# A change to a kernel

A Trainium2 kernel in raw Bass. Each change is traced through the code before it is run; then its result is given, and at the end why.

## The inputs

From the reference program:

~~~python
D_MODEL = 1024
BATCH = 1
SEQ = 512
DEPTH = 2
N_MIXERS = 2
PLE_DIM = 256
ATT_HEADS = 16
ATT_HEAD_DIM = 64
ATT_WIDTH = ATT_HEADS * ATT_HEAD_DIM
QUERY_BLOCK = 128
REC_HEADS = 8
REC_KEY_DIM = 128
REC_VAL_DIM = 128
REC_WIDTH = REC_HEADS * REC_KEY_DIM
REC_VWIDTH = REC_HEADS * REC_VAL_DIM
CHUNK = 64
N_ATT_LAYERS = (DEPTH + 1) // 2
N_REC_LAYERS = DEPTH // 2
EPS = 1e-6
DEPTH_2 = 1
GRID_W = 64
F32 = jnp.float32
HY_WIDTH = D_MODEL // 4
NA_HEAD_DIM = 64
NA_WIDTH = D_MODEL // 2
NA_HEADS = NA_WIDTH // NA_HEAD_DIM
POOL_WIDTH = D_MODEL // 4
POOL_WINDOWS = (2, 4, 8, 16)
POOL_GROUPS = len(POOL_WINDOWS)
POOL_GROUP_DIM = POOL_WIDTH // POOL_GROUPS
IN_WIDTH = 3 * HY_WIDTH + 3 * NA_WIDTH + POOL_WIDTH
SHORT_CONV = 3
FILTER_EMB = 33
FILTER_BANDS = (FILTER_EMB - 1) // 2
FILTER_HIDDEN = 64
DECAY_FAST = 0.3
DECAY_SLOW = 1.5
DECAY_TARGET = 1e-2
NA_KH_MAX = 8
NA_KW = 16
N_EXPERTS = 16
EC_CAPACITY = 2
EXPERT_FF = 2 * D_MODEL
_drawn_inputs = setup_inputs
def setup_inputs(seed=0):
    out = dict(first_inputs(seed))
    for name, value in second_inputs(seed + 1).items():
        if name != "x":
            out[name + "_2"] = value
    return out
def setup_inputs(seed=0):
    import zlib
    import numpy as np
    out = dict(_drawn_inputs(seed))
    spreads = {}
    factors = {'norm1_g_2': 3.758,
     'hy_short_b_2': 5.734,
     'hy_f_b1_2': 7.269,
     'hy_f_b2_2': 6.978,
     'hy_f_freq_2': 8.0,
     'na_rpb_2': 8.0,
     'mix_norm_g_2': 5.281,
     'norm2_g_2': 6.831,
     'final_g_2': 2.952}
    for name, (base, spread) in spreads.items():
        noise = np.random.default_rng([zlib.crc32(name.encode()), seed]).standard_normal(out[name].shape)
        drawn = base * np.exp(spread * noise) if base else spread * noise
        out[name] = __import__('jax').numpy.asarray(drawn.astype(out[name].dtype))
    for name, factor in factors.items():
        out[name] = (out[name] * factor).astype(out[name].dtype)
    return out
~~~

## The kernel

This version passes the check below. Parts that the changes do not touch are left out, as marked.

~~~python
from contextlib import ExitStack
import numpy as np
import concourse.bass as bass
from concourse import mybir
F32 = mybir.dt.float32
I32 = mybir.dt.int32
ALU = mybir.AluOpType
ACT = mybir.ActivationFunctionType
AX = mybir.AxisListType.X
P = 128
T = 512
TT = T // P
D = 1024
KT = D // P
# ... lines 15 to 20 left out
RPB_ROWS, RPB_COLS = 15, 31
NE = 16
CAP = 64
# ... lines 24 to 26 left out
MOE_BANKS = 4
# ... lines 28 to 32 left out
def constants():
    ident = np.eye(P, dtype=np.float32)
    causal = np.zeros((P, T), np.float32)
# ... lines 36 to 45 left out
    slots = np.broadcast_to(np.arange(1, CAP + 1, dtype=np.float32), (P, CAP))
    slot = (np.arange(P) % CAP + 1).astype(np.float32)[:, None]
    table = np.concatenate([ident, causal, reset, window, slots, slot], axis=1)
    masks = np.zeros((P, LEVELS, 2, P // 2), np.int32)
    for level in range(LEVELS):
        half = 1 << level
        t = np.arange(P // 2)
        for odd in range(2):
            s = P - 1 - r if odd else r
            left = (s // half) % 2 == 0
# ... lines 56 to 78 left out
class Ledger:
# ... lines 80 to 84 left out
        self.total = {"act": 0, "dve": 0}
# ... lines 86 to 89 left out
    def bank(self, name):
        return self.banks[self.index[name] % len(self.banks)]
    def nth(self, name):
        return self.index[name] + 1
    def drained(self, name):
        return self.drain_sem[self.reader[name]], self.rank[name]
    def reused(self, name):
        return self.index[name] >= len(self.banks)
    def freed(self, name):
        return self.drained(self.jobs[self.index[name] - len(self.banks)][0])
# ... lines 100 to 121 left out
def psum_jobs():
    def rows(name, first, second):
        yield (*name, 0), first
        yield (*name, 1), second
# ... lines 126 to 185 left out
        for part in "abcd":
# ... lines 187 to 231 left out
    def out2(i, half):
        for g in (0, 2, 1):
            yield ("out2", i, half, g), "dve"
# ... lines 235 to 237 left out
        for part in "bcd":
# ... lines 239 to 244 left out
        for part in range(2):
# ... lines 246 to 249 left out
        for part in range(2):
# ... lines 251 to 263 left out
        if m < NH // 2:
            yield from scores(m)
        yield ("o2", m - 1), "dve"
# ... lines 267 to 281 stand in the diff
LOOSE = 6
EXPERT_SLABS = [(kind, e, r) for kind, e in EXPERT_ORDER for r in range(8 if kind == "up" else 4)
                if (kind, e, r) not in (("up", 0, LOOSE), ("down", 1, 3))]
# ... lines 285 to 289 left out
def moe_jobs():
    def gathered(q):
        for half in range(2):
# ... lines 293 to 297 left out
                yield ("add", q, i, half), "dve"
    yield ("xs", 0, 0), "dve"
# ... lines 300 to 305 stand in the diff
                if q >= 1:
                    yield from added(q - 1)
                    yield ("where", q), "dve"
            if e % 2 == 1 and q + 1 < PAIRS:
                yield from gathered(q + 1)
            if e == 1:
                yield ("where", 0), "dve"
# ... lines 313 to 316 left out
    yield ("y", NE - 2), "act"
    for half in range(2):
        yield ("y", NE - 1, half), "act"
        yield from added(PAIRS - 1, (half,))
def two_blocks(nc, a, out):
    ctx = ExitStack()
    with ctx:
        def sb(name, cols, dt=F32, rows=P):
            return ctx.enter_context(nc.sbuf_tensor(name, [rows, cols], dt))
        def sem(name):
            return ctx.enter_context(nc.semaphore(name))
        arena = sb("arena", 49152)
        def cut(off, *dims, rows=P):
            n = int(np.prod(dims))
            v = arena[0:rows, off:off + n]
            if len(dims) == 2:
                return v.rearrange("p (a b) -> p a b", a=dims[0])
            if len(dims) == 3:
                return v.rearrange("p (a b c) -> p a b c", a=dims[0], b=dims[1])
            return v
        H = cut(0, TT, D)
# ... lines 338 to 395 left out
        pt2 = [18176, 18176 + 1024]
        mixT2 = cut(8192, KT, T)
# ... lines 398 to 404 stand in the diff
        hT = [cut(41984 if e == NE - 1 else 43008, 16, CAP) for e in range(NE)]
        sil = [cut(44032 + 512 * n, 512) for n in range(2)]
        hrow = cut(45056, 4, 512)
        ohp = cut(47104, TT, P)
        yrow, ohT = cut(47616, D), cut(48640, T)
        rows_out, last_junk = cut(32768, TT, D), cut(44032, 512)
        WIN = 80
        tab = sb("tab", P + T + T + WIN + CAP + 1)
        hT[NE - 2] = tab[:, P:P + 1024].rearrange("p (a b) -> p a b", a=16)
        ident, causal, reset = tab[:, 0:P], tab[:, P:P + T], tab[:, P + T:P + 2 * T]
        window, slots = tab[:, P + 2 * T:P + 2 * T + WIN], tab[:, P + 2 * T + WIN:P + 2 * T + WIN + CAP]
        slot_of = tab[:, P + 2 * T + WIN + CAP:P + 2 * T + WIN + CAP + 1]
# ... lines 417 to 434 left out
        aff = small[:, 96:160]
        pos = small[:, 284:348]
        rmax, rsumr = small[:, 224:228], small[:, 228:232]
        top8 = small[0:NE, 232:240]
        mean, root = small[:, 240:252], small[:, 252:264]
# ... lines 440 to 445 stand in the diff
        fpar = sb("fpar", 3)
        row = sb("row", D)
        poolw = sb("poolw", 2 * P)
        fw = sb("fw", 64 + 64)
        banks = [ctx.enter_context(nc.psum_tensor(f"bank{n}", [P, T], F32)) for n in range(8)]
        filled, by_act, by_dve = sem("filled"), sem("drained_act"), sem("drained_dve")
        led = Ledger(list(psum_jobs()), banks, by_act, by_dve)
        nth, drained = led.nth, led.drained
# ... lines 454 to 456 left out
        mean_set, root_set, half_set = sem("tile_mean_set"), sem("tile_root_set"), sem("minus_half_set")
# ... lines 458 to 462 left out
        def slab(name, src, kt, n, at, after, follows=None):
            if follows is None:
                slabs[name] = (src, kt, n, at, after, sem("_".join(str(x) for x in ("loaded", *name))))
# ... lines 466 to 473 left out
        def half_slabs(tag, w, places, after, c0=0, follows=None):
# ... lines 475 to 551 left out
        def need_slab(pe, name):
            _, kt, n, at, _, _ = slabs[name]
# ... lines 554 to 558 left out
        moe_filled, moe_act, moe_dve = sem("moe_filled"), sem("moe_drained_act"), sem("moe_drained_dve")
        moe = Ledger(list(moe_jobs()), banks[4:4 + MOE_BANKS], moe_act, moe_dve)
        ff_filled, sil_ready, h_ready2 = sem("gate_up_filled"), sem("silu_ready"), sem("hidden_ready")
        picks_ready = sem("picks_ready")
# ... lines 563 to 567 left out
        loop_ready = sem("onehot_ready")
# ... lines 569 to 598 left out
        mix_scaled, stat_added = sem("mix_scaled"), sem("squares_added")
        stat_mean, stat_root = sem("group_mean_set"), sem("group_root_set")
        yh_ready = sem("yh_ready")
# ... lines 602 to 607 stand in the diff
        @block.sync
        def _(sp):
            def load_x(i):
                sp.dma_start(H[:, i, :], a["x"][P * i:P * i + P, :]).then_inc(x_loaded[i], 16)
            load_x(0)
            for name, (src, kt, n, at, after, loaded) in slabs.items():
                if isinstance(after, int):
                    sp.wait_ge(h_done, after)
                elif after is not None:
                    sp.wait_ge(filled, nth(after))
                if name == ("bias",):
                    sp.wait_ge(scratch_written, 32 * NH)
                    for group in range(16):
                        half, r = divmod(group, 8)
                        rows = bass.AP(a["bias_rows"].tensor, 8 * 32 * RPB_ROWS * half + 32 * r,
                                       [[32 * RPB_ROWS, 8], [16 * 32 * RPB_ROWS, NH], [1, 256]])
                        sp.dma_start(raw2[8 * group:8 * group + 8, :, :], rows).then_inc(loaded, 16)
                    continue
                sp.dma_start(cut(at, kt, n), src).then_inc(loaded, 16)
# ... lines 627 to 644 left out
            def slab_free(n):
# ... lines 646 to 654 left out
                else:
                    sp.wait_ge(moe_filled, moe.nth(("y", e)))
            for n in range(len(EXPERT_SLABS)):
# ... lines 658 to 665 left out
                elif n == 4:
                    sp.dma_start(loose_down, a["w_down_2"][1][1536:2048, :].rearrange("(p k) n -> p k n", p=P)).then_inc(down_loaded, 16)
                    sp.wait_ge(filled, nth(("out2", 3, 1, 1)))
                elif n == 7:
# ... lines 670 to 673 left out
                    sp.wait_ge(filled, nth(("router", TT - 1)))
                elif n >= WRING + 4:
                    slab_free(n - WRING)
                shape, src = expert_slab(n)
# ... lines 678 to 681 left out
                elif n < WRING + 4:
                    rows = shape[0] // 2
# ... lines 684 to 701 left out
        def _(pool):
            roots = [0]
            def tile_root(c):
                roots[0] += 1
                pool.wait_ge(mean_set, roots[0])
                pool.tensor_tensor(tile_rstd[:, c:c + 1], tile_mean[:, c:c + 1], minus_half, ALU.pow).then_inc(root_set, 1)
                pool.wait_ge(root_set, roots[0])
# ... lines 709 to 782 left out
            def decayed_levels(h):
# ... lines 784 to 788 left out
                for level in range(LEVELS):
# ... lines 790 to 793 left out
                    left = lambda c: e[:, 0, level, :].rearrange("p (r c n s) -> p r c n s", r=2, c=2, s=half)[:, :, c]
# ... lines 795 to 896 left out
        def _(pe):
            def job_bank(name):
                if led.reused(name):
                    pe.wait_ge(*led.freed(name))
                return led.bank(name)
# ... lines 902 to 1054 left out
            for k in range(KT):
                at = 64 * (k % 2)
# ... lines 1057 to 1247 left out
            def pair_transposes(m):
                for n in range(2):
# ... lines 1250 to 1260 left out
                    pe.transpose(bank[0:64, 3 * P:4 * P], strips[3][:, 128:192], ident).then_inc(filled, 1)
# ... lines 1262 to 1329 left out
            def out_group2(i, half, g, ks):
                w = need_slab(pe, ("out2", half))
                bank = job_bank(("out2", i, half, g))
                for k in ks:
                    mm = pe.matmul(bank[:, :], mixT2[:, k, P * i:P * i + P], w[:, k, :], start=(k == ks[0]), stop=(k == ks[-1]))
                mm.then_inc(filled, 1)
            out_groups = ((0, (0, 1)), (2, (6, 7)), (1, (2, 3, 4, 5)))
            def out_rows2(i, half):
                for g, ks in out_groups:
                    out_group2(i, half, g, ks)
            def rows_turned(i):
                pe.wait_ge(*drained(("out2", i, 1, 1)))
                tile_transposes(("u", 3), i, H[:, i, :])
            def router(i, ks):
                if ks[0] == 0:
                    tile_done(("u", 3), i)
                    if i == 0:
                        pe.wait_ge(router_scaled, 1)
                    if led.reused(("router", i)):
                        pe.wait_ge(*led.freed(("router", i)))
                bank = led.bank(("router", i))
                for k in ks:
                    mm = pe.matmul(bank[:, 0:NE], hnT[:, k, P * i:P * i + P], w_small[:, k, :], start=(k == 0), stop=(k == KT - 1))
                if ks[-1] == KT - 1:
                    mm.then_inc(filled, 1)
# ... lines 1355 to 1357 left out
            out_rows2(0, 0)
            bank = job_bank(("stat",))
            pe.wait_ge(half_set, 3)
            pe.wait_ge(stat_added, 5)
            for i in range(TT):
                for g, (src, inv) in enumerate(((sq_hy, inv_256), (sq_na, inv_512), (sq_pool, inv_256))):
# ... lines 1364 to 1394 stand in the diff
            def expert_weights(n, *shape):
                extra = 1 + (n % WRING < 4 and n >= WRING)
                pe.wait_ge(w_loaded[n % WRING], 16 * (n // WRING + 1 + extra))
                return cut(wring[n % WRING], *shape)
            def moe_bank(name):
                if moe.reused(name):
                    pe.wait_ge(*moe.freed(name))
                return moe.bank(name)
            def gather_blocks(name, first, count):
                rows = H if name[1] < 2 else hn
# ... lines 1405 to 1412 left out
                mm.then_inc(moe_filled, 1)
            def gather_affinities(q):
                bank = moe_bank(("affs", q))
                for n in range(2):
                    e = 2 * q + n
                    for i in range(TT):
                        for part in range(2):
                            mm = pe.matmul(bank[64 * part:64 * part + 64, 2 * n:2 * n + 2], ohp[:, i, CAP * n:CAP * n + CAP],
                                           small[:, 96 + NE * i + e:177 + i:80 - (NE - 1) * i - e], start=(i == 0), stop=(i == TT - 1))
                mm.then_inc(moe_filled, 1)
            def gather(q):
                pe.wait_ge(picks_ready, q + 1)
# ... lines 1425 to 1427 left out
            def scatter(q, halves=(0, 1), tiles=range(TT)):
                pe.wait_ge(*moe.drained(("y", NE - 1, halves[0]) if q == PAIRS - 1 else ("y", 2 * q + 1)))
                pe.wait_ge(*moe.drained(("where", q)))
                for i in tiles:
                    for half in halves:
# ... lines 1433 to 1438 stand in the diff
                    e = 2 * q + n
                    mm = pe.matmul(bank[64 * n:64 * n + 64, :], ident[0:NE, e:e + 1].broadcast_to([NE, 64]), posT,
                                   start=True, stop=True)
                mm.then_inc(moe_filled, 1)
            def down(e):
                bank = moe_bank(("y", e))
                for b in range(4):
                    pe.wait_ge(*moe.drained(("hT", e, b)))
# ... lines 1447 to 1458 left out
                mm.then_inc(moe_filled, 1)
            pe.wait_ge(picks_ready, 1)
            gather_blocks(("xs", 0, 0), 0, 2)
            pe.wait_ge(*moe.drained(("xs", 0, 0)))
            for k in range(KT):
# ... lines 1464 to 1467 left out
                if k == 2:
                    gather_blocks(("xs", 0, 1), 2, 2)
                    gather_affinities(0)
                    pe.wait_ge(*moe.drained(("xs", 0, 1)))
                if k == 3:
# ... lines 1473 to 1478 stand in the diff
                            w = (loose[0][:, 512 * f:512 * f + 512] if part == 0
                                 else loose[1 + f // 2][:, 512 * (f % 2):512 * (f % 2) + 512])
                        else:
                            w = wgu[:, f // 2, part, 512 * (f % 2):512 * (f % 2) + 512] if k < 4 else wgu[:, 0, part, 512 * f:512 * f + 512]
                        mm = pe.matmul(banks[f][64 * part:64 * part + 64, :], xs[0][:, k, 0:CAP], w, start=(k == 0), stop=(k == KT - 1))
# ... lines 1484 to 1487 left out
            for e in range(NE):
                xe = xs[(e // 2) % 2]
                if e and e % 2 == 0:
                    pe.wait_ge(*moe.drained(("xs", e // 2, 1)))
                for kq in range(4 if e else 0):
# ... lines 1493 to 1506 left out
                    if e == NE - 2:
                        scatter(PAIRS - 2, tiles=(kq,))
                if e % 2 == 0:
# ... lines 1510 to 1512 left out
                    if q >= 1:
                        where(q)
# ... lines 1515 to 1521 stand in the diff
                    for j in range(4):
                        mm = pe.transpose(bank[:, CAP * j:CAP * j + CAP], hrow[64:P, b, j::4], ident[64:P, 64:P])
                    mm.then_inc(moe_filled, 1)
                if e < LAST:
                    down(e)
            down(NE - 2)
            for half in range(2):
                bank = moe_bank(("y", NE - 1, half))
                for b in range(4):
                    part, late = divmod(b, 2)
                    slab_ = 2 * half + part
                    pe.wait_ge(*moe.drained(("hT", NE - 1, b)))
# ... lines 1534 to 1542 left out
                mm.then_inc(moe_filled, 1)
                scatter(PAIRS - 1, (half,))
        @block.scalar
        def _(act):
# ... lines 1547 to 1555 left out
            def h_squares(i, ready, dst=junk):
# ... lines 1557 to 1562 left out
                act.activation(dst, H[:, i, :], ACT.Square, scale=1.0 / 32.0,
                               accum_out=tile_ss[:, 8 + i:9 + i]).then_inc(h_squared, 1)
# ... lines 1565 to 1567 left out
            def copy(dst, name, src=None, scale=1.0, func=ACT.Identity):
                act.wait_ge(filled, nth(name))
                bank = led.bank(name)
                act.activation(dst, bank[:, :] if src is None else src(bank), func, scale=scale).then_inc(by_act, 1)
# ... lines 1572 to 1592 left out
            def tail(layer):
                rows = y[layer]
                def gates(i):
                    act.wait_ge(*drained(("gate", layer, 3, i) if i < 2 else ("gate", layer, 7, i - 2)))
                    act.activation(rows[:, i, :], rows[:, i, :], ACT.Sigmoid).then_inc(gates_ready, 1)
# ... lines 1598 to 1629 left out
            act.activation(logf0[1], logf0[1], ACT.Exp).then_inc(forget_logs, 1)
# ... lines 1631 to 1683 left out
            def level_exps(h):
                act.wait_ge(expo_in, h + 1)
                left, right = expo[h % 2][:, 0], expo[h % 2][:, 1]
                act.activation(left, left, ACT.Exp, scale=-1.0)
                act.activation(right, right, ACT.Exp).then_inc(expo_done, 1)
            def chunk_exps(h):
# ... lines 1690 to 1692 left out
                act.activation(qd1, b1[h % 2], ACT.Exp).then_inc(last_done, 1)
# ... lines 1694 to 1696 left out
                act.activation(kd1[:, 0:384], kd1[:, 0:384], ACT.Exp).then_inc(last_done, 1)
# ... lines 1698 to 1768 left out
            for m in range(1, NH // 2 + 1):
# ... lines 1770 to 1778 left out
                for n in range(2):
                    copy(cut(pt2[n], T), ("pt2", 2 * m - 2 + n, 0))
# ... lines 1781 to 1784 left out
                        act.activation(sq_hy[:, n, :], hy[:, n, 0:T], ACT.Square).then_inc(hy_squared, 1)
                act.wait_ge(filled, nth(("o2", m - 1)))
                act.wait_ge(products, 2)
# ... lines 1788 to 1798 stand in the diff
                act.wait_ge(moe_filled, moe.nth(("y", e)))
                act.wait_ge(*moe.drained(("affs", e // 2)))
                slots = slice(64 * (e % 2), 64 * (e % 2) + 64)
                for half in range(2):
                    part = slice(64 * half, 64 * half + 64)
                    ins = act.activation(yrow[slots, 512 * half:512 * half + 512], moe.bank(("y", e))[part, :], ACT.Identity,
                                         scale=affs[(e // 2) % 2][part, 2 * (e % 2):2 * (e % 2) + 1])
                ins.then_inc(moe_act, 1)
            for e in range(NE):
                act.wait_ge(*moe.drained(("affs", e // 2)))
# ... lines 1809 to 1814 left out
                for b in range(4):
                    if b == 0 and 1 <= e < LAST:
                        act.wait_ge(moe_filled, moe.nth(("y", e - 1)))
                    act.wait_ge(moe_filled, moe.nth(("hT", e, b)))
# ... lines 1819 to 1824 left out
            act.wait_ge(*moe.drained(("affs", PAIRS - 1)))
            for half in range(2):
                act.wait_ge(moe_filled, moe.nth(("y", NE - 1, half)))
                for c in range(2):
                    part, at = slice(64 * c, 64 * c + 64), 512 * half + 256 * c
# ... lines 1830 to 1832 left out
                for i in range(TT):
                    act.wait_ge(*moe.drained(("add", PAIRS - 1, i, half)))
                    if half or i:
                        act.wait_ge(last_squared, TT * half + i)
                    act.activation(last_junk, H[:, i, 512 * half:512 * half + 512], ACT.Square, scale=1.0 / 32.0,
                                   accum_out=tile_ss[:, 2 * i + half:2 * i + half + 1]).then_inc(last_squared, 1)
# ... lines 1839 to 1843 left out
        def _(dve):
            steps = [0]
            def step(ins):
                steps[0] += 1
# ... lines 1848 to 1862 stand in the diff
                return r
            def h_root(n, i):
                dve.wait_ge(h_squared, 4 * n + i + 1)
                return tile_root(4 + i, tile_ss[:, 8 + i:9 + i], None)
# ... lines 1867 to 1885 left out
            def copy(dst, name, src=None):
                dve.wait_ge(filled, nth(name))
                bank = led.bank(name)
                dve.tensor_copy(dst, bank[:, :] if src is None else src(bank)).then_inc(by_dve, 1)
# ... lines 1890 to 1914 left out
            def mask_keys(m):
                dve.wait_ge(bias_loaded, 32 * (m + 1))
                for n in range(2):
                    dve.tensor_tensor(masked_bias[n].rearrange("p (c t) -> p c t", c=TT), key_bias[n].rearrange("p (c t) -> p c t", c=TT),
                                      causal[:, None, T - P:T].broadcast_to([P, TT, P]), ALU.add).then_inc(keys_masked, 1)
            def pair_shifted(m):
# ... lines 1921 to 1925 left out
                for i in range(TT):
                    own = slice(P * i, P * i + P)
# ... lines 1928 to 1951 left out
            def i1_rows():
# ... lines 1953 to 1975 left out
                first, second, fourth = i1_first, i1_second, i1_fourth
                for t in range(2):
                    add(second[t], 6, t, first[t]).then_inc(by_dve, 1)
# ... lines 1979 to 2034 left out
            def column_rows(i):
                dve.wait_ge(*drained(("u", 2, i, 1)))
                t1, t2, t3, t4 = [t.rearrange("p k (s r) -> p k s r", s=8)[:, :, :, 16 * (i - 2):16 * (i - 1)] for t in cols_t]
                rows = lambda k, i: UT[:, 4 * k:4 * k + 4, :].rearrange("p k (s r) -> p k s r", s=8)[:, :, :, 16 * i:16 * i + 16]
# ... lines 2039 to 2045 left out
            def column_joint(n):
                tag, m = COLUMNS[n]
                u2, u3, u4 = cols_u[n]
                first = cols_first[n]
# ... lines 2050 to 2070 left out
            def tail(layer, xT, gain, mix_ready, middle=None, strips=False):
# ... lines 2072 to 2152 left out
                def rows(i):
                    if i >= 2:
                        dve.wait_ge(filled, nth(("u", layer + 1, i - 2, 1)))
                    pre(layer + 1, i, u_rows[i % 2])
# ... lines 2157 to 2418 left out
            def filter_rows():
# ... lines 2420 to 2424 left out
                first, second = fh[0:1, 0, 0:256], fh[0:1, 0, 256:512]
# ... lines 2426 to 2496 left out
            def strip_scores(m):
# ... lines 2498 to 2501 left out
                for b in range(2):
                    for n in range(2):
# ... lines 2504 to 2506 left out
                        for s in (2 * b, 2 * b + 1):
                            w, at = strip_w[s], strip_w[s - 1] if s % 2 else 0
# ... lines 2509 to 2525 left out
            def spectrum_product(j, part):
                rows = slice(j, 4, 2)
# ... lines 2528 to 2598 left out
            dve.wait_ge(stat_mean, 1)
            dve.wait_ge(stat_root, 1)
            step(dve.tensor_tensor(root, rstd, rstd, ALU.mult))
# ... lines 2602 to 2610 stand in the diff
                    ins.then_inc(by_dve, 1)
# ... lines 2612 to 2657 stand in the diff
                                  slots[:, None, None, :].broadcast_to([P, TT, 2, CAP]), ALU.is_equal
                                  ).then_inc(picks_ready, 1)
            def gathered_blocks(name, first, count):
                dve.wait_ge(moe_filled, moe.nth(name))
                bank = moe.bank(name)
                dve.tensor_tensor(xs[name[1] % 2][:, first:first + count, :],
                                  bank[:, 0:P * count].rearrange("p (k s) -> p k s", k=count),
                                  gain_rows[:, first:first + count][:, :, None].broadcast_to([P, count, P]),
                                  ALU.mult).then_inc(moe_dve, 1)
            def slot_affinities(q):
                if q >= 2:
                    dve.wait_ge(*moe.drained(("y", 2 * q - 3)))
                dve.wait_ge(moe_filled, moe.nth(("affs", q)))
                dve.tensor_copy(affs[q % 2], moe.bank(("affs", q))[:, 0:4]).then_inc(moe_dve, 1)
            def gathered(q):
# ... lines 2673 to 2675 left out
                if q + 1 < PAIRS:
                    picks(q + 1)
            def add_rows(q, i, half):
                dve.wait_ge(moe_filled, moe.nth(("add", q, i, half)))
                c = slice(512 * half, 512 * half + 512)
                dve.tensor_tensor(H[:, i, c], H[:, i, c], moe.bank(("add", q, i, half))[:, :], ALU.add).then_inc(moe_dve, 1)
# ... lines 2682 to 2692 stand in the diff
                for i in range(TT):
                    ins = dve.tensor_copy(hn[:, i, :], H[:, i, :])
                ins.then_inc(rows_kept, 1)
            for e in range(NE):
                dve.wait_ge(*moe.drained(("affs", e // 2)))
                if e == 2:
                    dve.wait_ge(rows_kept, 1)
                if e == NE - 2:
# ... lines 2701 to 2703 left out
                for f in range(4):
# ... lines 2705 to 2707 left out
                    if e >= 1 and f == 0:
                        dve.wait_ge(moe_filled, moe.nth(("hT", e - 1, 3)))
# ... lines 2710 to 2721 left out
            def gained(i, half):
                c = slice(512 * half, 512 * half + 512)
                dve.wait_ge(*moe.drained(("add", PAIRS - 1, i, half)))
# ... lines 2725 to 2733 left out
            dve.scalar_tensor_tensor(m, tile_ss[:, 0:8:2], EPS, tile_ss[:, 1:8:2], ALU.add, ALU.add).then_inc(last_mean, 1)
# ... lines 2735 to 2748 left out
def kernel(**inputs):
# ... lines 2750 to 2779 left out
    a["bias_rows"] = nc.dram_tensor("bias_rows", (NH, 2, 8, 32 * RPB_ROWS), F32, kind="Internal").ap()
# ... lines 2781 to 2784 left out
~~~

## The check

Each version is built for the chip and then run in the instruction-level simulator with its race detector on. The run must end, and the outputs must be finite and agree with the reference within bounds. A version can fail by a data race, a semaphore race, a deadlock, NaN or inf, wrong values, a read of memory that it has not written, or a refusal by the build. The simulator fills memory that was never written with NaN and refuses most reads of bytes that still belong to an earlier tile.

## Change 1, to the kernel above

~~~diff
--- before.py
+++ after.py
@@ -267,15 +267,29 @@
     yield from out2(0, 0)
     yield ("stat",), "act"
     yield from out2(0, 1)
-    for i in range(1, TT):
-        yield from out2(i, 0)
-        yield from rows(("u", 3, i - 1), "dve", "act")
-        yield from out2(i, 1)
-        yield ("router", i - 1), "dve"
-    yield from rows(("u", 3, TT - 1), "dve", "act")
-    yield ("router", TT - 1), "dve"
-    yield ("aff",), "dve"
-    yield ("slot",), "dve"
+    yield from out2(1, 0)
+    yield from rows(("u", 3, 0), "dve", "act")
+    yield from out2(1, 1)
+    yield ("router", 0), "dve"
+    yield from out2(2, 0)
+    yield ("spread", 0), "act"
+    yield from rows(("u", 3, 1), "dve", "act")
+    yield from out2(2, 1)
+    yield ("router", 1), "dve"
+    yield ("out2", 3, 0, 0), "dve"
+    yield from rows(("u", 3, 2), "dve", "act")
+    for g in (2, 1):
+        yield ("out2", 3, 0, g), "dve"
+    yield ("spread", 1), "act"
+    yield ("router", 2), "dve"
+    for g in (0, 2):
+        yield ("out2", 3, 1, g), "dve"
+    yield ("spread", 2), "act"
+    yield ("out2", 3, 1, 1), "dve"
+    yield from rows(("u", 3, 3), "dve", "act")
+    yield ("router", 3), "dve"
+    yield ("spread", 3), "dve"
+    yield ("aff",), "act"
 LAST = NE - 2
 EXPERT_ORDER = [(kind, e) for e in range(LAST) for kind in ("up", "down")]
 EXPERT_ORDER += [(kind, e) for kind in ("up", "down") for e in range(LAST, NE)]
@@ -300,6 +314,7 @@
     yield ("xs", 0, 1), "dve"
     yield ("affs", 0), "dve"
     yield ("xs", 0, 2), "dve"
+    yield ("slot",), "dve"
     for q in range(PAIRS):
         for e in (2 * q, 2 * q + 1):
             if e % 2 == 0:
@@ -398,7 +413,8 @@
         sq_hy, sq_pool, sq_na = cut(40960, 2, T), cut(45584, 2, T), cut(47104, NH // 2, T)
         hn, hnT = cut(32768, TT, D), cut(36864, KT, T)
         loose_down, row_junk = cut(32768, 4, D), cut(45056, D)
-        affT, scratchT, selT, posT = [cut(off, T, rows=NE) for off in (47104, 48640, 45568, 45056)]
+        affT, scratchT, selT, posT = [cut(off, T, rows=NE) for off in (47616, 48640, 45568, 45056)]
+        spread, compared, not_after = cut(40960, 2, T), cut(48128, T), cut(47104, P)
         loose = [cut(41984, FF), cut(44032, 1024), cut(46080, 1024)]
         wring = [12288, 4096, 28672, 16384, 20480, 24576, 8192, 36864]
         xs = [cut(40960 + 1024 * n, KT, P) for n in range(2)]
@@ -440,6 +456,8 @@
         minus_half, inv_256, inv_512 = small[:, 264:265], small[:, 265:266], small[:, 266:267]
         affs = [small[:, 267:271], small[:, 348:352]]
         tile_ss, tile_mean, tile_rstd, tile_tmp = [small[:, c:c + 12] for c in (272, 160, 172, 184)]
+        ranks = sb("ranks", 56)
+        counts, place_of = ranks[:, 0:48].rearrange("p (e i n) -> p e i n", e=2, i=TT), ranks[:, 48:56]
         wfl = sb("wfl", KT * AH)
         w_small = wfl[:, :].rearrange("p (k n) -> p k n", k=KT)
         bf = sb("bf", 1)
@@ -602,6 +620,7 @@
         cols_summed, cols_rows, bias_scaled = sem("column_weights_summed"), sem("column_rows_summed"), sem("bias_scaled")
         hy_edges, poolw_zero = sem("hy_edges"), sem("pool_weights_zeroed")
         rt_in, rt_exp, rt_out = sem("router_shifted"), sem("router_exponentials"), sem("affinities_ready")
+        counted = sem("tokens_counted")
         poolw_loaded = sem("pool_weights_loaded")
         final_in = sem("final_rows")
         block = ctx.enter_context(nc.Block())
@@ -1364,31 +1383,37 @@
                     mm = pe.matmul(bank[:, 3 * i + g:3 * i + g + 1], src[:, 0, P * i:P * i + P], inv, start=True, stop=True)
             mm.then_inc(filled, 1)
             out_rows2(0, 1)
-            for i in range(1, TT):
-                out_rows2(i, 0)
-                rows_turned(i - 1)
-                if i < TT - 1:
-                    out_rows2(i, 1)
-                    router(i - 1, range(KT))
-                else:
-                    out_group2(i, 1, *out_groups[0])
-                    out_group2(i, 1, *out_groups[1])
-                    router(i - 1, range(0, 5))
-                    out_group2(i, 1, *out_groups[2])
-                    router(i - 1, range(5, KT))
-            rows_turned(TT - 1)
-            router(TT - 1, range(KT))
-            pe.wait_ge(*led.freed(("aff",)))
-            bank = led.bank(("aff",))
-            pe.wait_ge(rt_out, 1)
+            def spread_affinities(i):
+                bank = job_bank(("spread", i))
+                pe.wait_ge(rt_out, i + 1)
+                for e in range(2):
+                    mm = pe.transpose(bank[:, P * e:P * e + P], aff[:, NE * i + e:NE * i + e + 1].broadcast_to([P, P]), ident)
+                mm.then_inc(filled, 1)
+            out_rows2(1, 0)
+            rows_turned(0)
+            out_rows2(1, 1)
+            router(0, range(KT))
+            out_rows2(2, 0)
+            spread_affinities(0)
+            rows_turned(1)
+            out_rows2(2, 1)
+            router(1, range(KT))
+            out_group2(3, 0, *out_groups[0])
+            rows_turned(2)
+            out_group2(3, 0, *out_groups[1])
+            out_group2(3, 0, *out_groups[2])
+            spread_affinities(1)
+            router(2, range(KT))
+            out_group2(3, 1, *out_groups[0])
+            out_group2(3, 1, *out_groups[1])
+            spread_affinities(2)
+            out_group2(3, 1, *out_groups[2])
+            rows_turned(3)
+            router(3, range(KT))
+            spread_affinities(3)
+            bank = job_bank(("aff",))
             for i in range(TT):
                 mm = pe.transpose(bank[0:NE, P * i:P * i + P], aff[:, NE * i:NE * i + NE], ident)
-            mm.then_inc(filled, 1)
-            pe.wait_ge(*led.freed(("slot",)))
-            bank = led.bank(("slot",))
-            pe.wait_ge(loop_ready, 1)
-            for i in range(TT):
-                mm = pe.transpose(bank[:, NE * i:NE * i + NE], posT[:, P * i:P * i + P], ident[0:NE, 0:NE])
             mm.then_inc(filled, 1)
             pe.wait_ge(by_act, led.total["act"])
             pe.wait_ge(by_dve, led.total["dve"])
@@ -1433,6 +1458,20 @@
                         bank = moe_bank(("add", q, i, half))
                         pe.matmul(bank[:, :], ohT[:, P * i:P * i + P], yrow[:, 512 * half:512 * half + 512], start=True, stop=True
                                   ).then_inc(moe_filled, 1)
+            def slots_turned():
+                bank = moe_bank(("slot",))
+                pe.wait_ge(loop_ready, 1)
+                for i in range(TT):
+                    mm = pe.transpose(bank[:, NE * i:NE * i + NE], posT[:, P * i:P * i + P], ident[0:NE, 0:NE])
+                mm.then_inc(moe_filled, 1)
+            def where_first():
+                bank = moe_bank(("where", 0))
+                for i in range(TT):
+                    for n in range(2):
+                        at = TT * n + i
+                        mm = pe.matmul(bank[64 * n:64 * n + 64, P * i:P * i + P], place_of[:, at:at + 1].broadcast_to([P, 64]), ident,
+                                       start=True, stop=True)
+                mm.then_inc(moe_filled, 1)
             def where(q):
                 bank = moe_bank(("where", q))
                 for n in range(2):
@@ -1473,6 +1512,8 @@
                     gather_blocks(("xs", 0, 2), 4, 4)
                 if k == 4:
                     pe.wait_ge(*moe.drained(("xs", 0, 2)))
+                if k == 7:
+                    slots_turned()
                 for f in range(4):
                     for part in range(2):
                         if k == LOOSE:
@@ -1515,7 +1556,7 @@
                 if e % 2 == 1 and e < NE - 1:
                     gather(e // 2 + 1)
                 if e == 1:
-                    where(0)
+                    where_first()
                 for b in range(4):
                     pe.wait_ge(h_ready2, 4 * e + b + 1)
                     bank = moe_bank(("hT", e, b))
@@ -1788,11 +1829,32 @@
                 act.activation(token_order(sq_na[:, m - 1, :]), strip_major(led.bank(("o2", m - 1))[:, :]), ACT.Square
                                ).then_inc(na_squared, 1)
             copy(mean, ("stat",), src=lambda b: b[:, 0:12])
-            for i in range(TT):
+            def raw_turned(i):
+                copy(hnT[:, 4:8, P * i:P * i + P], ("u", 3, i, 1), src=lambda b: b[:, :].rearrange("p (k t) -> p k t", k=4))
+            def router_exp(i):
+                act.wait_ge(rt_in, i + 1)
+                own = aff[:, NE * i:NE * i + NE]
+                act.activation(own, own, ACT.Exp).then_inc(rt_exp, 1)
+            def spread_kept(i):
+                copy(spread[:, :, P * i:P * i + P], ("spread", i), src=lambda b: b[:, 0:256].rearrange("p (e t) -> p e t", e=2))
+            def row_squares(i):
                 h_squares(i, drained(("out2", i, 1, 1)), row_junk)
-                copy(hnT[:, 4:8, P * i:P * i + P], ("u", 3, i, 1), src=lambda b: b[:, :].rearrange("p (k t) -> p k t", k=4))
-            act.wait_ge(rt_in, 1)
-            act.activation(aff, aff, ACT.Exp).then_inc(rt_exp, 1)
+            row_squares(0)
+            raw_turned(0)
+            row_squares(1)
+            router_exp(0)
+            spread_kept(0)
+            raw_turned(1)
+            row_squares(2)
+            router_exp(1)
+            raw_turned(2)
+            spread_kept(1)
+            router_exp(2)
+            spread_kept(2)
+            row_squares(3)
+            raw_turned(3)
+            router_exp(3)
+            copy(affT, ("aff",), src=lambda b: b[0:NE, :])
             def weighted(e):
                 if e >= 2 and e % 2 == 0:
                     act.wait_ge(moe_filled, moe.nth(("add", e // 2 - 1, TT - 1, 1)))
@@ -1848,15 +1910,18 @@
                 ins.then_inc(dve_step, 1)
                 dve.wait_ge(dve_step, steps[0])
             tile_roots = [0]
-            def tile_root(c, first, second):
+            def tile_root(c, first, second, meanwhile=None):
                 tile_roots[0] += 1
+                n = tile_roots[0]
                 r, m, t = tile_rstd[:, c:c + 1], tile_mean[:, c:c + 1], tile_tmp[:, c:c + 1]
                 if second is None:
                     dve.tensor_scalar(m, first, EPS, None, ALU.add).then_inc(mean_set, 1)
                 else:
                     dve.tensor_scalar(m, first, second, EPS, ALU.add, ALU.add).then_inc(mean_set, 1)
-                dve.wait_ge(mean_set, tile_roots[0])
-                dve.wait_ge(root_set, tile_roots[0])
+                if meanwhile is not None:
+                    meanwhile()
+                dve.wait_ge(mean_set, n)
+                dve.wait_ge(root_set, n)
                 step(dve.scalar_tensor_tensor(t, r, m, r, ALU.mult, ALU.mult))
                 step(dve.tensor_scalar(t, t, -0.5, 1.5, ALU.mult, ALU.add))
                 step(dve.tensor_tensor(r, r, t, ALU.mult))
@@ -2602,9 +2667,9 @@
             step(dve.tensor_tensor(root, root, mean, ALU.mult))
             step(dve.tensor_scalar(root, root, -0.5, 1.5, ALU.mult, ALU.add))
             step(dve.tensor_tensor(rstd, rstd, root, ALU.mult))
-            def out_rows(i, half):
+            def out_rows(i, half, groups=(0, 2, 1)):
                 c = slice(512 * half, 512 * half + 512)
-                for g in (0, 2, 1):
+                for g in groups:
                     dve.wait_ge(filled, nth(("out2", i, half, g)))
                     ins = dve.scalar_tensor_tensor(H[:, i, c], led.bank(("out2", i, half, g))[:, :], rstd[:, 3 * i + g:3 * i + g + 1],
                                                    H[:, i, c], ALU.mult, ALU.add)
@@ -2612,46 +2677,106 @@
                     dve.wait_ge(*drained(("out2", i, half, g)))
             def raw_turned(i):
                 copy(hnT[:, 0:4, P * i:P * i + P], ("u", 3, i, 0), src=lambda b: b[:, :].rearrange("p (k t) -> p k t", k=4))
-            def row_root(i):
+            def row_root(i, meanwhile=None):
                 dve.wait_ge(h_squared, 13 + i)
-                tile_root(4 + i, tile_ss[:, 8 + i:9 + i], None)
+                tile_root(4 + i, tile_ss[:, 8 + i:9 + i], None, meanwhile)
             def logits(i):
                 dve.wait_ge(filled, nth(("router", i)))
                 dve.tensor_scalar(aff[:, NE * i:NE * i + NE], led.bank(("router", i))[:, 0:NE], tile_rstd[:, 4 + i:5 + i], None, ALU.mult
                                   ).then_inc(by_dve, 1)
+            def softmax(i):
+                own = aff[:, NE * i:NE * i + NE]
+                most, total = rmax[:, i:i + 1], rsumr[:, i:i + 1]
+                dve.wait_ge(*drained(("router", i)))
+                step(dve.tensor_reduce(most, own, AX, ALU.max))
+                dve.tensor_scalar(own, own, most, None, ALU.subtract).then_inc(rt_in, 1)
+                dve.wait_ge(rt_exp, i + 1)
+                step(dve.tensor_reduce(total, own, AX, ALU.add))
+                step(dve.reciprocal(total, total))
+                dve.tensor_scalar(own, own, total, None, ALU.mult).then_inc(rt_out, 1)
+                dve.wait_ge(rt_out, i + 1)
+            count_total = [0]
+            def count(e, i, part, others, op):
+                n = others.shape[-1]
+                dve.tensor_scalar(compared[:, 0:n], others, aff[:, NE * i + e:NE * i + e + 1], None, op, ALU.add,
+                                  accum_out=counts[:, e, i, part:part + 1]).then_inc(counted, 1)
+                count_total[0] += 1
+            def count_earlier(i, e):
+                count(e, i, 0, spread[:, e, 0:P * i], ALU.is_ge)
+            def count_tile(i, e):
+                if i < TT - 1:
+                    dve.wait_ge(*drained(("spread", i)))
+                    fresh = spread[:, e, P * i:P * i + P]
+                else:
+                    dve.wait_ge(filled, nth(("spread", i)))
+                    fresh = led.bank(("spread", i))[:, P * e:P * e + P]
+                for earlier in range(i):
+                    count(e, earlier, i, fresh, ALU.is_gt)
+                count(e, i, 4, fresh, ALU.is_gt)
+                dve.scalar_tensor_tensor(compared[:, 0:P], fresh, aff[:, NE * i + e:NE * i + e + 1], not_after, ALU.is_equal, ALU.mult,
+                                         accum_out=counts[:, e, i, 5:6]).then_inc(counted, 1)
+                count_total[0] += 1
             out_rows(0, 0)
             out_rows(0, 1)
-            for i in range(1, TT):
-                out_rows(i, 0)
-                raw_turned(i - 1)
-                row_root(i - 1)
-                out_rows(i, 1)
-                logits(i - 1)
-            raw_turned(TT - 1)
             step(dve.memset(scratchT, 1.0))
-            row_root(TT - 1)
-            logits(TT - 1)
-            av = aff.rearrange("p (i e) -> p i e", i=TT)
-            dve.wait_ge(*drained(("router", TT - 1)))
-            step(dve.tensor_reduce(rmax, av, AX, ALU.max))
-            dve.tensor_tensor(av, av, rmax[:, :, None].broadcast_to([P, TT, NE]), ALU.subtract).then_inc(rt_in, 1)
-            dve.wait_ge(rt_exp, 1)
-            step(dve.tensor_reduce(rsumr, av, AX, ALU.add))
-            step(dve.reciprocal(rsumr, rsumr))
-            dve.tensor_tensor(av, av, rsumr[:, :, None].broadcast_to([P, TT, NE]), ALU.mult).then_inc(rt_out, 1)
-            dve.wait_ge(rt_out, 1)
-            copy(affT, ("aff",), src=lambda b: b[0:NE, :])
-            dve.wait_ge(*drained(("aff",)))
-            for r in range(CAP // 8):
-                step(dve.max(top8, affT))
-                step(dve.match_replace(affT, top8, affT, -1.0))
-            step(dve.tensor_scalar(selT, affT, 0.0, None, ALU.is_lt))
-            step(dve.tensor_tensor_scan(posT, scratchT, selT, 0.0, ALU.mult, ALU.add))
-            dve.tensor_tensor(posT, posT, selT, ALU.mult).then_inc(loop_ready, 1)
-            copy(pos, ("slot",), src=lambda b: b[:, 0:64])
-            dve.wait_ge(*drained(("slot",)))
-            dve.wait_ge(*drained(("slot",)))
+            step(dve.memset(ranks[:, 0:48], 0.0))
+            step(dve.tensor_scalar(not_after, causal[:, T - P:T], 0.0, None, ALU.is_ge))
+            out_rows(1, 0)
+            raw_turned(0)
+            row_root(0)
+            out_rows(1, 1)
+            logits(0)
+            softmax(0)
+            out_rows(2, 0)
+            raw_turned(1)
+            for e in range(2):
+                count_tile(0, e)
+            row_root(1)
+            out_rows(2, 1)
+            logits(1)
+            softmax(1)
+            out_rows(3, 0, (0,))
+            raw_turned(2)
+            row_root(2)
+            out_rows(3, 0, (2, 1))
+            logits(2)
+            softmax(2)
+            for e in range(2):
+                count_earlier(1, e)
+                count_tile(1, e)
+            out_rows(3, 1, (0, 2))
+            for e in range(2):
+                count_earlier(2, e)
+            count_tile(2, 0)
+            out_rows(3, 1, (1,))
+            raw_turned(3)
+            row_root(3, lambda: count_tile(2, 1))
+            logits(3)
+            softmax(3)
+            for e in range(2):
+                count_earlier(3, e)
+            for e in range(2):
+                count_tile(3, e)
+            dve.wait_ge(counted, count_total[0])
+            dve.tensor_reduce(place_of, ranks[:, 0:48].rearrange("p (m n) -> p m n", n=6), AX, ALU.add).then_inc(by_dve, 1)
+            dve.wait_ge(*drained(("spread", 3)))
             posv = pos.rearrange("p (i e) -> p i e", i=TT)
+            def first_picks():
+                dve.tensor_tensor(ohp.rearrange("p i (e s) -> p i e s", e=2),
+                                  place_of.rearrange("p (e i) -> p i e", e=2)[:, :, :, None].broadcast_to([P, TT, 2, CAP]),
+                                  slots[:, None, None, :].broadcast_to([P, TT, 2, CAP]), ALU.is_equal
+                                  ).then_inc(picks_ready, 1)
+            def other_places():
+                dve.wait_ge(*drained(("aff",)))
+                for r in range(CAP // 8):
+                    step(dve.max(top8, affT))
+                    step(dve.match_replace(affT, top8, affT, -1.0))
+                step(dve.tensor_scalar(selT, affT, 0.0, None, ALU.is_lt))
+                step(dve.tensor_tensor_scan(posT, scratchT, selT, 0.0, ALU.mult, ALU.add))
+                dve.tensor_tensor(posT, posT, selT, ALU.mult).then_inc(loop_ready, 1)
+                dve.wait_ge(moe_filled, moe.nth(("slot",)))
+                dve.tensor_copy(pos, moe.bank(("slot",))[:, 0:64]).then_inc(moe_dve, 1)
+                dve.wait_ge(*moe.drained(("slot",)))
             def picks(q):
                 dve.tensor_tensor(ohp.rearrange("p i (e s) -> p i e s", e=2),
                                   posv[:, :, 2 * q:2 * q + 2][:, :, :, None].broadcast_to([P, TT, 2, CAP]),
@@ -2682,11 +2807,12 @@
             def place(q):
                 dve.wait_ge(moe_filled, moe.nth(("where", q)))
                 dve.tensor_scalar(ohT, moe.bank(("where", q))[:, :], slot_of, None, ALU.is_equal).then_inc(moe_dve, 1)
-            picks(0)
+            first_picks()
             gathered_blocks(("xs", 0, 0), 0, 2)
             gathered_blocks(("xs", 0, 1), 2, 2)
             slot_affinities(0)
             gathered_blocks(("xs", 0, 2), 4, 4)
+            other_places()
             picks(1)
             def keep_rows():
                 dve.wait_ge(moe_filled, moe.nth(("y", 1)))
~~~

### Trace

1. Hunks in order.
- psum_jobs: `("spread", i)` added (0 to 2 read by act, 3 by dve); `aff` becomes an act job; `slot` leaves.
- moe_jobs: `("slot",)` after `("xs", 0, 2)`.
- Arena: affT to 47616; new spread 40960, compared 48128, not_after 47104.
- New `ranks` (56 columns), new semaphore `counted`.
- PE: new order with `spread_affinities`; `slots_turned` at k == 7; `where_first` instead of `where(0)`.
- ACT: squares, exps and spread copies per tile; affT copied here.
- DVE: `tile_root` gains `meanwhile`; softmax per tile, rank counts, `place_of`, `first_picks`, `other_places`.

2. Does the PE issue jobs in ledger order? Numbering from out2(1,0): 0-2 out2(1,0); 3,4 u0; 5-7 out2(1,1); 8 router0; 9-11 out2(2,0); 12 spread0; 13,14 u1; 15-17 out2(2,1); 18 router1; 19 out2(3,0,0); 20,21 u2; 22,23 out2(3,0,2) and (3,0,1); 24 spread1; 25 router2; 26,27 out2(3,1,0) and (3,1,2); 28 spread2; 29 out2(3,1,1); 30,31 u3; 32 router3; 33 spread3; 34 aff. The new PE calls run in that order, so every `nth` value is right.

3. Do the readers drain by rank? ACT jobs: u0, spread0, u1, u2, spread1, spread2, u3, aff. ACT code: `raw_turned(0)`, `spread_kept(0)`, `raw_turned(1)`, `raw_turned(2)`, `spread_kept(1)`, `spread_kept(2)`, `raw_turned(3)`, `copy(affT, ("aff",)`. Equal. The DVE order also matches, split out_rows(3,...) included, ending with logits(3) and the `tensor_reduce(place_of ...).then_inc(by_dve, 1)` that stands for spread3. Ranks agree.

4. Can the waits form a cycle? With 8 banks job k needs job k-8 drained. First trip: spread0 (12) needs 4 and `rt_out` 1; softmax(0) precedes out_rows(2,0) on DVE and needs router0 (8), issued earlier. ACT reaches router_exp(0) after row_squares(1), which needs out2(1,1,1), drained before logits(0). Middle: u2 (20) needs spread0 drained, whose inputs are already issued; spread1 needs `rt_out` 2, set before DVE takes out2(3,0,0), and router1 is ahead of it on PE. Last: spread2 (28) needs `rt_out` 3; softmax(2) needs router2 (25), and router_exp(2) follows spread_kept(1), job 24. count_tile(2,0) needs spread2 drained, and nothing in its chain needs out2(3,1,1). row_squares(3) then follows out2(3,1,1). router3 (32) needs 24; aff (34) needs 26. No cycle.

5. Does `meanwhile` disturb tile_root? `n = tile_roots[0]` is fixed before the call; count_tile(2,1) uses no `step` and no root. Closed.

6. New storage. spread 40960..41984 lies on sq_hy; ACT writes it after `copy(mean, ("stat",)`, whose wait follows the stat matmuls. xs[0] lies on spread, but DVE writes it only after `dve.wait_ge(counted, count_total[0])`. not_after 47104..47232 shares ohp's bytes; its last read is counted before `first_picks`. affT 47616..48128 and compared 48128..48640 lie under yrow; weighted(0) waits for y 0, which needs hidden rows that DVE makes after `other_places`. scratchT sits under ohT, first written by place(0), later still on DVE. Nothing here is read too early. The growth is 224 bytes per partition; the full total cannot be formed.

7. Are the rank slots complete? `counts` is e=2, i=4, n=6. Tile 0 uses parts 1,2,3,4,5; tile 1 uses 0,2,3,4,5; tile 3 uses 0,4,5. Unwritten parts are zero from `step(dve.memset(ranks[:, 0:48], 0.0))`. Earlier tokens count by is_ge, later by is_gt, own tile by is_gt plus equality under not_after, which counts the token itself. Ranks are 1..512. The causal triangle's lines are left out; its orientation would matter only for ties within a tile. `slots` holds 1..64, so `is_equal` picks the best 64.

8. Ranks order an expert's slots by value where posT orders them by token. Is that wrong? Gather uses place_of in `first_picks`, affinities are gathered with that ohp, and `where_first` uses place_of again: `at = TT * n + i` matches the (e i) layout. The slot permutation cancels. posT still serves pairs q >= 1.

9. Are the operands legal? The transpose input broadcasts a column to [P, P]; out[j, p] = aff[p], as needed. count_tile(3) takes one PSUM input plus SBUF not_after, within the one-PSUM-input rule. `tensor_scalar(..., None, op, ALU.add, accum_out=...)` gives the reduction by its second op; the printed lines show no other use of that form, so some doubt remains.

10. Softmax ordering: logits drained wait, `rt_in`, `rt_exp` i+1, `rt_out` i+1 all step once per tile, each with one producer. ACT and DVE touch the same 16 columns in turn. spread3 waits for `rt_out` 4, which also covers the aff transposes.

11. Every count writes `compared[:, 0:n]` with no wait between counts. Is that an unordered write pair? All are DVE instructions; nobody reads compared. The Trainium skill states VectorE's queue is strict FIFO and warns of a same-engine read after write without a semaphore; its measured hazards are stale reads, and none occurs on compared. The accumulator cells are distinct and read only after the `counted` total. Against this, ACT's final loop does wait on `last_squared` before reusing last_junk, so a strict detector that flags write after write on one engine remains possible. The printed lines do not prove it.

12. MoE ledger: DVE drains xs00, xs01, affs0, xs02, slot in job order; PE issues slot at k == 7, after xs02 at k == 3. `slots_turned` waits for `loop_ready`, which `other_places` raises after aff is drained by ACT. gather(1) waits for `picks_ready` 2 from picks(1), after pos is drained. where_first falls where job ("where", 0) stands. The four start=True blocks per half are independent and do not accumulate. PE's `by_act` and `by_dve` totals include the new jobs before banks 4..7 change ledger.

13. SP waits: `nth(("out2", 3, 1, 1))` is still the last out2 job, and router3 is still the last reader of hnT, so the ring loads stay safe.

14. Weighing: no cycle, wrong count or early read was found. The riskiest new access is the repeated unwaited write of compared; FIFO on one engine and the absence of a reader cover it, with some doubt about the detector and the accumulating form. A pass is the forecast, with a data race as the next likeliest outcome.

Verdict before the run: it passes the check (chance of passing: 62 in 100).

### Result

The version failed with a data race.

~~~text
RaceCondition: Single-core race (core 0)
WRITE(arena) without proper synchronization with prior op WRITE(arena) which is DVE instruction #1370, but this WRITE is only synchronized with DVE instructions through #1368.
Prior Instruction I-11306 : DVE TensorScalarPtr wait:S[drained_act]>=121 out=[dt.float32@arena_set+48128:[[49152, 128], [1, 128]], dt.float32@ranks_set+4:[[56, 128], [1, 1]]] in=[dt.float32@arena_set+40960:[[49152, 128], [1, 128]], dt.float32@small_set+96:[[352, 128], [1, 1]]] op0=AluOpType.is_gt reverse0=False op1=AluOpType.add reverse1=False apply_transpose=False is_tensor_scalar_addr=False is_scalar_tensor_tensor=False is_tensor_tensor_scan=False negate_second_output=False  update:S[tokens_counted]++1
Current Instruction I-11307 : DVE TensorScalarPtr out=[dt.float32@arena_set+48128:[[49152, 128], [1, 128]], dt.float32@ranks_set+5:[[56, 128], [1, 1]]] in=[dt.float32@arena_set+40960:[[49152, 128], [1, 128]], dt.float32@small_set+96:[[352, 128], [1, 1]], dt.float32@arena_set+47104:[[49152, 128], [1, 128]]] op0=AluOpType.is_equal reverse0=False op1=AluOpType.mult reverse1=False apply_transpose=False is_tensor_scalar_addr=False is_scalar_tensor_tensor=True is_tensor_tensor_scan=False negate_second_output=False  update:S[tokens_counted]++1
~~~

## Why change 1 failed

Another version passed the same check. Against the failing version:

~~~diff
--- before.py
+++ after.py
@@ -414,7 +414,7 @@
         hn, hnT = cut(32768, TT, D), cut(36864, KT, T)
         loose_down, row_junk = cut(32768, 4, D), cut(45056, D)
         affT, scratchT, selT, posT = [cut(off, T, rows=NE) for off in (47616, 48640, 45568, 45056)]
-        spread, compared, not_after = cut(40960, 2, T), cut(48128, T), cut(47104, P)
+        spread, compared, compared_wide, not_after = cut(40960, 2, T), cut(48128, T), cut(47232, 384), cut(47104, P)
         loose = [cut(41984, FF), cut(44032, 1024), cut(46080, 1024)]
         wring = [12288, 4096, 28672, 16384, 20480, 24576, 8192, 36864]
         xs = [cut(40960 + 1024 * n, KT, P) for n in range(2)]
@@ -2696,13 +2696,24 @@
                 dve.tensor_scalar(own, own, total, None, ALU.mult).then_inc(rt_out, 1)
                 dve.wait_ge(rt_out, i + 1)
             count_total = [0]
+            def left(wide, e):
+                if wide:
+                    dve.wait_ge(counted, count_total[0] - (0 if e else 1))
+                    return compared[:, 0:384] if e else compared_wide
+                n = count_total[0] % 4
+                if count_total[0] > 4:
+                    dve.wait_ge(counted, count_total[0] - 3)
+                return compared[:, P * n:P * n + P]
             def count(e, i, part, others, op):
                 n = others.shape[-1]
-                dve.tensor_scalar(compared[:, 0:n], others, aff[:, NE * i + e:NE * i + e + 1], None, op, ALU.add,
+                dst = left(part == 0, e)[:, 0:n]
+                dve.tensor_scalar(dst, others, aff[:, NE * i + e:NE * i + e + 1], None, op, ALU.add,
                                   accum_out=counts[:, e, i, part:part + 1]).then_inc(counted, 1)
                 count_total[0] += 1
-            def count_earlier(i, e):
-                count(e, i, 0, spread[:, e, 0:P * i], ALU.is_ge)
+            def count_earlier(i):
+                for e in range(2):
+                    count(e, i, 0, spread[:, e, 0:P * i], ALU.is_ge)
+                dve.wait_ge(counted, count_total[0])
             def count_tile(i, e):
                 if i < TT - 1:
                     dve.wait_ge(*drained(("spread", i)))
@@ -2713,7 +2724,7 @@
                 for earlier in range(i):
                     count(e, earlier, i, fresh, ALU.is_gt)
                 count(e, i, 4, fresh, ALU.is_gt)
-                dve.scalar_tensor_tensor(compared[:, 0:P], fresh, aff[:, NE * i + e:NE * i + e + 1], not_after, ALU.is_equal, ALU.mult,
+                dve.scalar_tensor_tensor(left(False, e), fresh, aff[:, NE * i + e:NE * i + e + 1], not_after, ALU.is_equal, ALU.mult,
                                          accum_out=counts[:, e, i, 5:6]).then_inc(counted, 1)
                 count_total[0] += 1
             out_rows(0, 0)
@@ -2741,20 +2752,18 @@
             out_rows(3, 0, (2, 1))
             logits(2)
             softmax(2)
+            count_earlier(1)
             for e in range(2):
-                count_earlier(1, e)
                 count_tile(1, e)
             out_rows(3, 1, (0, 2))
-            for e in range(2):
-                count_earlier(2, e)
+            count_earlier(2)
             count_tile(2, 0)
             out_rows(3, 1, (1,))
             raw_turned(3)
             row_root(3, lambda: count_tile(2, 1))
             logits(3)
             softmax(3)
-            for e in range(2):
-                count_earlier(3, e)
+            count_earlier(3)
             for e in range(2):
                 count_tile(3, e)
             dve.wait_ge(counted, count_total[0])
~~~

The message names a pair inside the first `count_tile(0, 0)`. With `i` = 0 the loop `for earlier in range(i)` is empty. `count(e, i, 4, fresh, ALU.is_gt)` is I-11306, writing 128 columns at 48128 and its count at `ranks` +4. The `scalar_tensor_tensor` into `compared[:, 0:P]` is I-11307, writing the same 128 columns and `ranks` +5. I-11307 carries no wait. Its DVE order reaches only #1368, while the prior write is #1370. Both raise `counted`, but the only printed wait on it is `dve.wait_ge(counted, count_total[0])`, after all counts.

The rule comes from the message: a second write to the same bytes by DVE needs a wait or an explicit drain that shows the first one complete.

The repair's `left` gives narrow counts four quarters of `compared`. The count at total k waits for k - 3, which covers the quarter's previous writer at k - 4. Total 4 falls on a wide count, so `> 4` skips nothing. Wide counts alternate between `compared_wide` and `compared`, with a full wait before the second and after the pair. This orders the writes and does not merely hide them.

On a chip only the checker objects, as the code shows: nothing reads `compared`, the accumulator cells are distinct, and the reduce and later overwrites follow the total wait.

The trace in hindsight. Step 11 reached the fault and closed it wrongly. It asked whether the repeated writes of `compared[:, 0:n]` form an unordered pair, then argued from "VectorE's queue is strict FIFO" and from the lack of a reader. FIFO is issue order. The Trainium skill's VectorE page says a same-engine read after write still needs a semaphore and does not say that write after write is exempt, so no rule supported the closure.

The printed code pointed the other way. The step itself cited ACT's wait on `last_squared` before rewriting `last_junk`, a sink with no printed reader. `step` likewise makes DVE wait for its own instruction. Step 14 then ranked as merely possible a pair that stands on every schedule.

Step 11 also overstated that no wait stands between any counts: the waits of `softmax` and of the bank drains separate some groups. The unordered pairs are within a group, beginning with the first two counts. The doubt about the accumulating form in step 9 was not what failed; the message shows both instructions built.

To carry over. When a change runs several DVE instructions, or several ACT instructions, into a shared throwaway output, check that each rewrite has a wait or an explicit drain that shows the previous writer complete. Having no reader makes the bytes harmless on a chip but does not satisfy the race detector.
